# A change to a kernel

A Trainium2 kernel in Tile. Each change is traced through the code before it is run; then its result is given, and at the end why.

## The inputs

From the reference program:

~~~python
D_MODEL = 1024
BATCH = 1
SEQ = 1024
DEPTH = 2
DEC_BATCH = 8
DEC_SEQ = 4
PAST_LEN = 256
PAGE_SIZE = 128
N_EVEN = (DEPTH + 1) // 2
N_ODD = DEPTH // 2
D_A = D_MODEL // 2
N_BLK_A = 8
CONV_W = 4
RG_C = 8.0
DH_B = 64
H_B = (D_MODEL // 2) // DH_B
W_B = H_B * DH_B
DIL_PATTERNS = ((128, 1), (512, 4), (2048, 16))
WIN_MAX = 2048
DH_C = 64
H_C = (D_MODEL // 2) // (2 * DH_C)
W_C = H_C * 2 * DH_C
DK_D = 128
DV_D = 128
H_D = (D_MODEL // 2) // DV_D
W_DK = H_D * DK_D
W_D = H_D * DV_D
CHUNK_D = 16
N_BUCKETS = 32
T5_MAX_DIST = 2048
N_BIAS = H_B
Q_BLK = 128
IN_AB = 2 * D_A + 4 * W_B
OUT_AB = D_A + W_B
IN_CD = 4 * W_C + 2 * W_DK + 2 * W_D
OUT_CD = W_C + W_D
EPS = 1e-6
NEG = -1e30
kernel_name = 'hawk_longnet_diff_hgrn2_hybrid_step'
~~~

The reference program's inputs, by name, type and shape:

~~~text
x_prompt: float32 [1, 1024, 1024]
x_sample: float32 [8, 4, 1024]
state_conv_a: float32 [1, 8, 3, 512]
state_h_a: float32 [1, 8, 512]
cache_win_k: float32 [1, 8, 256, 8, 64]
cache_win_v: float32 [1, 8, 256, 8, 64]
cache_k_c: float32 [1, 20, 128, 4, 128]
cache_v_c: float32 [1, 20, 128, 4, 128]
state_s_d: float32 [1, 8, 4, 128, 128]
page_table: int32 [8, 2]
norm_g: float32 [2, 1024]
norm_final: float32 [1024]
rel_bias: float32 [32, 8]
w_in_ab: float32 [1, 1024, 3072]
conv_w_a: float32 [1, 4, 512]
conv_b_a: float32 [1, 512]
w_r_a: float32 [1, 8, 64, 64]
b_r_a: float32 [1, 8, 64]
w_i_a: float32 [1, 8, 64, 64]
b_i_a: float32 [1, 8, 64]
lam_a: float32 [1, 512]
w_out_ab: float32 [1, 1024, 1024]
w_in_cd: float32 [1, 1024, 4096]
lam_c: float32 [1, 4, 64]
subln_c: float32 [1, 128]
lb_d: float32 [2, 512]
gnorm_d: float32 [1, 128]
w_out_cd: float32 [1, 1024, 1024]
~~~

## The kernel

This version passes the check below. Parts that the changes do not touch are left out, as marked.

~~~python
import math
from contextlib import ExitStack
import numpy as np
import concourse.bass as bass
import concourse.tile as tile
from concourse import mybir
F32 = mybir.dt.float32
F32R = mybir.dt.float32r
I32 = mybir.dt.int32
U32 = mybir.dt.uint32
AF = mybir.ActivationFunctionType
ALU = mybir.AluOpType
PSUM = bass.MemoryType.PSUM
DRAM = bass.MemoryType.DRAM
P = 128
D = 1024
KC = D // P
SEQ = 1024
NB = 8
TS = 4
NS = NB * TS
NT = SEQ + NS
# ... lines 23 to 25 left out
TT = [(128 * i, 128) for i in range(8)] + [(SEQ, NS)]
NEG = -1e30
EPS = 1e-6
LAM_INIT = 0.8 - 0.6 * math.exp(-0.3)
LL = 1152
# ... lines 31 to 42 left out
def _constants():
    f = np.float32
    delta = 1023 - np.arange(LL)
    oh = np.zeros((32, LL), f)
    oh[_bucket(delta), np.arange(LL)] = 1
    cnt = (delta <= 128).astype(int) + ((delta % 4 == 0) & (delta <= 512)) + ((delta % 16 == 0) & (delta <= 2048))
    cnt = np.where(delta >= 0, cnt, 0)
    lb = np.where(cnt > 0, np.log(np.maximum(cnt, 1)), NEG).astype(f)
    lc = np.where(delta >= 0, 0, NEG).astype(f)
    line = np.ascontiguousarray(np.broadcast_to(np.stack([lb, lc])[None], (8, 2, LL)).astype(f))
# ... lines 53 to 68 left out
    csel = np.zeros((P, 2), f)
# ... lines 70 to 81 left out
class Trunk:
    def __init__(self, tc, I, O):
        self.tc, self.nc, self.I, self.O = tc, tc.nc, I, O
        self.n = 0
        self.ph = ""
        self.early = {}
# ... lines 88 to 94 left out
    def T(self, pool, shape, dt, tag, **kw):
        return pool.tile(shape, dt, tag=tag, name=self.nm(tag), **kw)
    def setup(self):
        nc, I = self.nc, self.I
        cp = self.cp
        T = self.T
        self.ident = T(cp, [P, P], F32, "ident")
        nc.sync.dma_start(self.ident, I["c_ident"])
        self.ones_r = T(cp, [P, P], F32R, "ones")
        self.ones = self.ones_r.bitcast(F32)
        nc.vector.memset(self.ones, 1.0)
        self.eps = T(cp, [P, 1], F32, "eps")
        nc.vector.memset(self.eps, EPS)
    def setup_a_load(self, sp):
        nc, I, T, cp = self.nc, self.I, self.T, self.cp
        self.flip = T(cp, [P, P], F32, "flip")
        nc.sync.dma_start(self.flip, I["c_flip"])
        if True:
            rows = T(sp, [46, P], F32, "rows")
            r = 0
            pos = {}
            def load(name, ap, n):
                nonlocal r
                nc.sync.dma_start(rows[r:r + n, :], ap)
                pos[name] = r
                r += n
            load("conv_w", I["conv_w_a"].rearrange("o t (j p) -> (o t j) p", p=P), 16)
            load("conv_b", I["conv_b_a"].rearrange("o (j p) -> (o j) p", p=P), 4)
            load("b_r", I["b_r_a"].rearrange("o (j a) d -> (o j) (a d)", a=2), 4)
            load("b_i", I["b_i_a"].rearrange("o (j a) d -> (o j) (a d)", a=2), 4)
            load("lam", I["lam_a"].rearrange("o (j p) -> (o j) p", p=P), 4)
            load("lb", I["lb_d"].rearrange("o (j p) -> (o j) p", p=P), 8)
            load("subln", I["subln_c"], 1)
            load("gnorm", I["gnorm_d"], 1)
            self.pos = pos
            st_rows = T(sp, [32, 512], F32, "st_rows")
# ... lines 131 to 202 stand in the diff
        nc.sync.dma_start(oh, I["c_oh"])
# ... lines 204 to 219 stand in the diff
        return self.tpsum() if self.ph == "a" and self.npj % 2 else self.T(self.ps_p, [P, 512], F32, "pj")
    def tpsum(self):
        return self.T(self.ps_t, [P, 512], F32, "tp")
    def line_ap(self, m, off, dims):
        ln = self.lines[m][0]
        return bass.AP(ln.tensor, ln.offset + off, dims)
    def rms(self, pool, ss, log):
        for o in self.rms_steps(pool, ss, log):
            pass
        return o
    def rms_steps(self, pool, ss, log=True, eng=None):
        nc = self.nc
        n = ss.shape[1]
        s = self.T(pool, [P, 4, n], F32, "nrm")
        rows = ss.shape[0]
        v, r, u, o = (s[:rows, i] for i in range(4))
        eng = eng or nc.vector
        eng.tensor_scalar(v, ss, 1.0 / D, EPS, ALU.mult, ALU.add)
        yield o
        if log:
            nc.scalar.activation(u, v, AF.Ln)
            yield o
            nc.scalar.activation(r, u, AF.Exp, scale=-0.5)
            yield o
        else:
            nc.scalar.activation(u, v, AF.Sqrt)
            nc.vector.reciprocal(r, u)
        eng.tensor_tensor(u, r, r, ALU.mult)
        yield o
        if eng is nc.gpsimd:
            eng.tensor_tensor(u, u, v, ALU.mult)
            yield o
            eng.tensor_scalar(u, u, -0.5, 1.5, ALU.mult, ALU.add)
            yield o
            eng.tensor_tensor(o, u, r, ALU.mult)
            yield o
            return
        nc.vector.scalar_tensor_tensor(u, u, -0.5, v, ALU.mult, ALU.mult)
        yield o
        nc.vector.scalar_tensor_tensor(o, u, 1.5, r, ALU.add, ALU.mult)
        yield o
    def norm_rows(self, pool, x, rows, g, out):
        nc = self.nc
        ss = self.T(pool, [P, 1], F32, "nss")[:rows]
        nc.scalar.activation(out[:rows], x[:rows], AF.Square, accum_out=ss)
        r = self.rms(pool, ss, False)
        nc.vector.scalar_tensor_tensor(out[:rows], x[:rows], r, g[:rows], ALU.mult, ALU.mult)
    def norm_last(self, pool, x, g, out, store):
        nc = self.nc
        halves = slice(0, D // 2), slice(D // 2, D)
        ss = self.T(pool, [P, 2], F32, "nss2")
# ... lines 271 to 293 left out
    def to_xt(self, xn, rows, t0, pools=None):
# ... lines 295 to 304 left out
    def gain(self, pool, ap_row, tag):
        g = self.T(pool, [P, D], F32, tag)
        self.nc.sync.dma_start(g, bass.AP(ap_row.tensor, ap_row.offset, [[0, P], [1, D]]))
        return g
# ... lines 309 to 322 left out
    def spend(self, engine, cost, after=0.0):
# ... lines 324 to 326 left out
        self.ops, self.late, self.units = {}, [], 0.0
# ... lines 328 to 331 left out
        for _ in self.projection(*jobs):
            pass
    def projection(self, *jobs):
# ... lines 335 to 340 left out
        for t0, n in BLKS:
            for (hi, lo), (_, _, evac) in zip(ws, jobs):
                ps = self.pj()
                xh_, xl_ = self.xt(t0, n)
                for k in range(KC):
                    xh, xl = xh_[:, k], xl_[:, k]
# ... lines 347 to 378 left out
    def later(self, dt, f, key=None):
        self.late.append((self.clk["pe"] + dt, f, key))
        self.late.sort(key=lambda x: x[0])
# ... lines 382 to 395 left out
    def qkv(self, w, cols, outs, j, split):
        nc, T = self.nc, self.T
# ... lines 398 to 401 left out
        V = T(self.ap_, [P, 8, split, 2, P // split], F32R, "V")
# ... lines 403 to 418 left out
        Q = []
# ... lines 420 to 461 left out
        self.ops[j] = (Q, Kh, Kl, V, ready)
    def qk_pair(self, w, cols, outs, j, V):
        nc, T = self.nc, self.T
        cv, cq, ck = cols
        (kp, ks_), _ = outs
        Q, K = (T(self.ap_, [P, 2, SEQ], F32R, x) for x in ("Q2", "K2"))
# ... lines 468 to 494 left out
        self.ops[j] = (Q, K, V, ready)
# ... lines 496 to 500 left out
        nc, T = self.nc, self.T
        nk = P * (qb + 1)
        st = T(self.ap_, [P, 6], F32, "sst")
# ... lines 504 to 523 left out
    def score_steps(self, j, bts, qb, prs):
        nc, T = self.nc, self.T
        nk = P * (qb + 1)
        box = []
        def segment(s):
            Q, K, _, _ = self.ops[j]
# ... lines 530 to 568 left out
        nc, T = self.nc, self.T
        pt = self.tpsum()
# ... lines 571 to 577 left out
        ph = T(self.ap_, [P, 512], F32R, "PH")
# ... lines 579 to 586 left out
        nc, T = self.nc, self.T
# ... lines 588 to 616 left out
        nc, T = self.nc, self.T
# ... lines 618 to 667 left out
        rows, held = [0.0] * len(order), {}
# ... lines 669 to 716 left out
        for _ in fill:
            pass
    def sample_attn(self, m, load_k, load_v, is_c):
        nc, T, tc = self.nc, self.T, self.tc
        sp = self.sp
# ... lines 722 to 742 left out
        bs, bn, pr = sc1[:, 2688:2944], sc1[:, 2944:3008].rearrange("p (g s) -> p g s", g=2), sc1[:, 3008:3296]
        wx, per, most = (16, 4, 2048) if is_c else (32, 2, 1536)
        rows = 2 * wx
        def at(g, f, b):
# ... lines 747 to 749 left out
        left = most + 8 * rows
# ... lines 751 to 759 left out
        for g in range(2):
            sc = T(self.ps_s, [P, 512], F32, "sc")
# ... lines 762 to 825 left out
        for g in range(2):
# ... lines 827 to 832 left out
            for b4 in range(4):
# ... lines 834 to 836 left out
                before = rows * (b4 % per)
                ob = banks[b4 // per][:before + rows]
                for hf in range(2):
                    for v in parts(vr[:, hf]):
                        o = at(g, hf, b4)
                        nc.tensor.matmul(ob, sc2[:, o - before:o + rows], v, start=False, stop=(hf == 1),
                                         skip_group_check=True)
                    yield
            out = T(self.ps_v, [P, 512], F32, "pv")
            ev = T(self.wp, [P, 2, 512], F32, "wraw")
            for q, ob in enumerate(banks):
                nc.scalar.copy(ev[:, q], ob)
# ... lines 849 to 853 left out
            else:
                for a in range(2):
                    r = slice(64 * a, 64 * a + 64)
                    nc.vector.tensor_copy(self.ys[r, :, 16 * g:16 * g + 16].rearrange("p j (q x) -> p j q x", q=2),
                                          out[r, :128].rearrange("p (q j a x) -> p j q a x", q=2, j=4, a=2)[:, :, :, a])
    def jobs_a(self, j, w):
        nc = self.nc
        XP = SEQ + 3 + NB * 7
        xp = self.T(self.tp_, [P, XP], F32, "xp")
        xs = xp[:, SEQ + 3:].rearrange("p (b r) -> p b r", b=NB)
        def evac(ps, t0, n):
            m = min(n, SEQ - t0)
# ... lines 866 to 872 stand in the diff
        pc, pos = self.pc, self.pos
        nc.gpsimd.memset(xp[:, 0:3], 0.0)
        nc.gpsimd.tensor_copy(xs[:, :, 0:3], self.stA[:, j, 0:24].rearrange("p (b r) -> p b r", b=NB))
        cs = self.cs[:, j]
        nc.gpsimd.tensor_copy(cs[:, 0:3], xp[:, SEQ:SEQ + 3])
        nc.gpsimd.tensor_copy(cs[:, 3:27].rearrange("p (b r) -> p b r", b=NB), xs[:, :, 4:7])
        xc = T(pool, [P, NT], F32, "xc")
        cw = [pc[:, pos["conv_w"] + 4 * t + j:pos["conv_w"] + 4 * t + j + 1] for t in range(4)]
        cb = pc[:, pos["conv_b"] + j:pos["conv_b"] + j + 1]
        xcs = xc[:, SEQ:].rearrange("p (b t) -> p b t", b=NB)
        for o, i in ((xc[:, :SEQ], lambda t: xp[:, t:t + SEQ]), (xcs, lambda t: xs[:, :, t:t + 4])):
            nc.vector.tensor_scalar(o, i(0), cw[0], cb, ALU.mult, ALU.add)
            for t in range(1, 4):
                nc.vector.scalar_tensor_tensor(o, i(t), cw[t], o, ALU.mult, ALU.add)
        return xc
    def mixer_a(self, j, bw, xc):
        nc, T, pool = self.nc, self.T, self.tq_
        pc, pos = self.pc, self.pos
        cs = self.cs[:, j]
        gt = []
        for which, bname in ((0, "b_r"), (1, "b_i")):
            g = T(pool, [P, NT], F32, f"gate{which}")
            for t0, n in BLKS:
                ps = T(self.ps_s, [P, 512], F32, "sc")
                nc.tensor.matmul(ps[:, :n], bw[:, which, j], xc[:, t0:t0 + n], start=True, stop=True)
                nc.scalar.activation(g[:, t0:t0 + n], ps[:, :n], AF.Sigmoid, bias=pc[:, pos[bname] + j:pos[bname] + j + 1])
            gt.append(g)
        r, gi = gt
        th = T(pool, [P, NT], F32, "th")
        aa = T(pool, [P, NT], F32, "aa")
        nc.scalar.activation(th, r, AF.Tanh, scale=self.sp8[:, 0, j:j + 1])
        nc.scalar.activation(aa, r, AF.Exp, scale=self.sp8[:, 1, j:j + 1])
# ... lines 905 to 925 left out
    def gate(self, w, c0, pool, tag, tanh):
        g, job = self.gate_job(w, c0, pool, tag, tanh)
        self.project(job)
        return g
    def gate_job(self, w, c0, pool, tag, tanh):
        nc = self.nc
        g = self.T(pool, [P, NT], F32, tag)
        def evac(ps, t0, n):
            o = g[:, t0:t0 + n]
            if tanh:
                nc.scalar.activation(o, ps, AF.Tanh, scale=0.5)
                nc.vector.scalar_tensor_tensor(o, o, 1.0, ps, ALU.add, ALU.mult)
            else:
                nc.scalar.activation(o, ps, AF.Sigmoid)
                nc.vector.tensor_tensor(o, o, ps, ALU.mult)
        return g, (w, c0, evac)
# ... lines 942 to 950 left out
    def operands(self, early, halves, i):
        nc = self.nc
        t0, rows = TT[i]
# ... lines 954 to 961 left out
        def space():
            return early.tile([P, 4, P], F32, tag="yin", name=self.nm("yin"), bufs=2)[:, :, :rows]
# ... lines 964 to 966 left out
        def rest():
# ... lines 968 to 974 left out
    def out_proj(self, early, pool, ws, halves, resid, sink, steps, new_xt, first):
        nc, T = self.nc, self.T
        order = list(range(KC)) if halves[0] is not None else [4, 5, 6, 7, 0, 1, 2, 3]
        for i in (0, 1, 2, 3, 4, 5, 6, 8, 7):
# ... lines 979 to 988 left out
            if i:
                yh, yl, rest = self.operands(early, halves, i)
            else:
                yh, yl, rest = first
            rest()
            for n in range(2):
# ... lines 995 to 1008 left out
                if yl is None:
                    rest = T(self.wp, [P, D], F32, "wraw")[:rows, :512]
# ... lines 1011 to 1013 left out
    def head_norm(self, o, blocks, gcol, pool, tag):
        nc, T = self.nc, self.T
        for i, g in enumerate(blocks):
            t0, t1 = g[0][0], g[-1][0] + g[-1][1]
            sq = T(pool, [P, t1 - t0 if tag != "t32" else NT], F32, tag)[:, :t1 - t0]
# ... lines 1019 to 1028 left out
        nc, T = self.nc, self.T
        sq = T(pool, [P, NT], F32, "hsq")
# ... lines 1031 to 1048 left out
        nc.scalar.activation(sq, sq, AF.Exp, scale=-0.5)
        nc.vector.scalar_tensor_tensor(o, o, self.gnh, sq, ALU.mult, ALU.mult)
    def head_norm_sample(self, o, gcol, pool):
        nc, T = self.nc, self.T
        sq = T(pool, [P, 4, NS], F32, "shn")
        flat = sq.rearrange("p j x -> p (j x)")
        nc.scalar.activation(sq, o, AF.Square)
        ps = T(self.ps_s, [P, 512], F32, "sc")
# ... lines 1057 to 1061 left out
        nc, T, pool = self.nc, self.T, self.tp_
# ... lines 1063 to 1071 left out
        V = T(pool, [P, 9, P], F32, "VD")
# ... lines 1073 to 1094 left out
        self.ops[j] = q, qa, kk, V, tot, ready
# ... lines 1096 to 1114 left out
    def mixer_d(self, j, y):
        nc, T, pool = self.nc, self.T, self.tp_
        CH = 8
        qs = 0.5 * 128 ** -0.5
        q, qa, kk, V, tot, ready = self.ops[j]
        att = T(pool, [P, CH, P], F32, "att")
        atS = T(pool, [NS, NS], F32, "atS")
        at = [ready[0] + 1.2]
# ... lines 1123 to 1200 left out
        for g in range(2):
            acc = None
            for i in range(4):
# ... lines 1204 to 1221 left out
                S = S2
# ... lines 1223 to 1272 left out
        for _ in fill:
            pass
    def run(self, ctx):
        nc, tc, T, I, O = self.nc, self.tc, self.T, self.I, self.O
        self.cp = ctx.enter_context(tc.tile_pool(name="const", bufs=1))
        self.dp = ctx.enter_context(tc.tile_pool(name="scratch", bufs=1, space=DRAM))
        self.ps_p = ctx.enter_context(tc.tile_pool(name="ps_p", bufs=2, space=PSUM))
        self.ps_s = ctx.enter_context(tc.tile_pool(name="ps_s", bufs=3, space=PSUM))
        self.ps_t = ctx.enter_context(tc.tile_pool(name="ps_t", bufs=2, space=PSUM))
        self.ps_v = ctx.enter_context(tc.tile_pool(name="ps_v", bufs=1, space=PSUM))
        self.xp = ctx.enter_context(tc.tile_pool(name="xt", bufs=1))
        self.X = {}
        for part in range(2):
            self.new_xt(part)
        wp = ctx.enter_context(tc.tile_pool(name="w", bufs=2))
        class Weights:
            def tile(s, shape, dt, tag, name):
                return wp.tile(shape, dt, tag=tag, name=name, bufs=3 if tag == "wraw" else 2)
        self.wp = Weights()
        x1d = T(self.dp, [NT, D], F32, "x1d")
        yd = [T(self.dp, [4, P, NT], F32, f"yd{i}") for i in range(2)]
        def xrow(i):
            t0, rows = TT[i]
            return I["x_prompt"][0, t0:t0 + rows] if i < 8 else I["x_sample"].rearrange("b t d -> (b t) d")
        self.ph = "n"
        self.grow = T(self.wp, [P, D], F32, "wraw")[0:1]
        nc.scalar.dma_start(self.grow, I["norm_g"][0:1, :])
        nc.scalar.preload_act_table_set("natural_log_exp_and_others")
        stA = ExitStack()
        self.yp = stA.enter_context(tc.tile_pool(name="tAy", bufs=2))
        self.tp_ = stA.enter_context(tc.tile_pool(name="tAx", bufs=2))
# ... lines 1304 to 1310 stand in the diff
            nc.scalar.dma_start(x1d[t0:t0 + rows], x1[:rows])
            self.to_xt(xn, rows, t0)
        with ExitStack() as st:
            sample = self.phase_b(st)
            self.ph = "o"
            self.finish_layer(I["w_out_ab"][0], (yd[0], None), I["norm_g"][1], xrow, sink0, sample, None, True)
        self.phase_d(yd[1])
        def sink1(i, t0, rows, x2, xn, c=slice(0, D)):
            nc.sync.dma_start(O["y_p"][t0:t0 + rows, c] if i < 8 else O["y_s"], xn[:rows])
        with ExitStack() as st:
            sample = self.phase_c(st)
            self.ph = "p"
            self.finish_layer(I["w_out_cd"][0], (None, yd[1]), I["norm_final"],
                              lambda i: x1d[TT[i][0]:TT[i][0] + TT[i][1]], sink1, sample, self.sublnS, False)
    def normed(self, pool, xrow, jobs):
        nc, T, I = self.nc, self.T, self.I
        w, early = I["w_in_ab"][0], {}
        ss = T(pool, [P, 9], F32, "ss")
        nc.gpsimd.memset(ss, 1.0)
        ops, at = [], {}
        lat = 0.15
        rank = 0
        def op(name, engine, cost, deps, f):
# ... lines 1334 to 1353 stand in the diff
        load_x(3)
        load_w(1)
# ... lines 1356 to 1361 stand in the diff
        def square(i):
            sq = self.T(pool, [P, D], F32, "sq", bufs=1)
            nc.scalar.activation(sq[:TT[i][1]], xs[i][:TT[i][1]], AF.Square, accum_out=ss[:TT[i][1], i:i + 1])
        g = [T(self.ps_v, [P, 512], F32, "pv"), T(self.ps_s, [P, 512], F32, "sc")]
        def gain(h):
            nc.tensor.matmul(g[h], self.ones[0:1, :], self.grow[:, 512 * h:512 * h + 512], start=True, stop=True)
        idle = T(self.ps_s, [P, 512], F32, "sc")
# ... lines 1369 to 1388 stand in the diff
            def step(steps=steps, i0=i0, i1=i1):
                o = next(steps)
                for i in range(i0, i1):
                    rt[i] = o[:, i - i0:i - i0 + 1]
            e = small[0]
# ... lines 1394 to 1407 stand in the diff
                        vals[i, h] = pt.rearrange("p (i t) -> p i t", i=4)[:, :, :rows]
                    def high(i=i, h=h, t0=t0, rows=rows):
                        nc.scalar.copy(self.xt(t0, rows)[0][:, 4 * h:4 * h + 4, :], vals[i, h])
                    def low(i=i, h=h, t0=t0, rows=rows):
# ... lines 1412 to 1427 stand in the diff
            for jb, (_, _, evac) in enumerate(jobs):
                bank = []
                for k in range(KC):
                    def products(k=k, jb=jb, t0=t0, m=m, bank=bank):
                        if k == 0:
                            bank.append(T(self.ps_p, [P, 512], F32, "pj")[:, :m])
                        hi, lo = early[jb]
                        xh, xl = (x[:, k] for x in self.xt(t0, m))
                        nc.tensor.matmul(bank[0], hi[:, k], xh, start=(k == 0), stop=False)
                        nc.tensor.matmul(bank[0], lo[:, k], xh, start=False, stop=False)
                        nc.tensor.matmul(bank[0], hi[:, k], xl, start=False, stop=(k == KC - 1))
# ... lines 1439 to 1461 stand in the diff
    def finish_layer(self, w_out, halves, gain, resid, sink, sample, norm, new_xt):
        with ExitStack() as ph:
            o1 = ph.enter_context(self.tc.tile_pool(reuse_waits="tile", name=self.nm("o"), bufs=1))
            op = ph.enter_context(self.tc.tile_pool(reuse_waits="tile", name=self.nm("o"), bufs=1))
            o2 = ph.enter_context(self.tc.tile_pool(reuse_waits="tile", name=self.nm("ob"), bufs=2))
            ws = {}
            for k in range(KC):
                kk = k if halves[0] is not None else (k + 4) % KC
                ws[kk] = self.out_weight(o1 if k < 5 else op, w_out, kk, k > 3 or k % 2)
                if k == 4:
                    first = self.operands(op, halves, 0)
            steps = self.sample_part(o2, sample, norm)
            g = self.gain(op, gain, "gain")
            def done(i, t0, rows, x1):
                xn = self.T(op, [P, D], F32, "xn")
                if i == 7 and not new_xt:
                    return self.norm_last(o2, x1, g, xn, lambda c: sink(i, t0, rows, x1[:, c], xn[:, c], c))
                self.norm_rows(o2, x1, rows, g, xn)
                sink(i, t0, rows, x1, xn)
            self.out_proj(op, o2, ws, halves, resid, done, steps, new_xt, first)
    def phase_a(self, yd, ph, first):
        nc, tc, T, I, O = self.nc, self.tc, self.T, self.I, self.O
        self.ph = "a"
        w = I["w_in_ab"][0]
        if True:
            self.tq_ = ph.enter_context(tc.tile_pool(name="tA", bufs=2))
            one = ph.enter_context(tc.tile_pool(name="tA1", bufs=1))
            bw = T(one, [P, 2, 4, P], F32, "bw")
# ... lines 1490 to 1492 left out
                for a in range(2):
                    nc.sync.dma_start(bw[64 * a:64 * a + 64, which, :, 64 * a:64 * a + 64], wv[a])
            self.cs = T(self.cp, [P, 4, 36], F32, "cs")
            chunks = [first]
            xc = self.conv_a(0, *first[2:4])
            sp = ph.enter_context(tc.tile_pool(name="setup2", bufs=1))
            with tc.manual_schedule(engines={mybir.EngineType.PE}):
                for j in range(4):
                    if j < 3:
                        chunks.append(self.jobs_a(j + 1, w))
                        self.project(chunks[j + 1][0])
# ... lines 1504 to 1512 stand in the diff
                    nc.gpsimd.tensor_tensor(y, y, chunks[j][4], ALU.mult)
                    nc.sync.dma_start(yd[j], y)
    def ends_a(self):
        nc, O, T = self.nc, self.O, self.T
        pt = T(self.ps_s, [P, 512], F32, "sc")
        for j in range(4):
            nc.tensor.transpose(pt[:36, P * j:P * j + P], self.cs[:, j], self.ident)
        rows = T(self.ap_, [P, 512], F32, "kst")[:36]
        nc.scalar.copy(rows, pt[:36])
        nc.sync.dma_start(O["conv_a_p"], rows[0:3])
        nc.sync.dma_start(O["conv_a_s"], rows[3:27])
        nc.sync.dma_start(O["h_a_p"], rows[27:28])
        nc.sync.dma_start(O["h_a_s"], rows[28:36])
    def open_attention(self, st):
        self.sm = st.enter_context(self.tc.tile_pool(name=self.nm("y"), bufs=1))
        self.Y = self.T(self.sm, [P, 2, SEQ], F32, "Y")
        self.ys = self.T(self.sm, [P, 4, NS], F32, "ys")
        self.yraw, self.yb = (self.T(self.dp, [2, P, SEQ], F32, f"{self.ph}y{i}") for i in range(2))
    def attention(self, m, w, cq, ck, cv, cg, kname, vname, split, groups, norm):
        nc, T, O = self.nc, self.T, self.O
        y = self.Y
        with ExitStack() as ph:
# ... lines 1535 to 1538 left out
            else:
                self.qS, self.kS = self.stA, self.cs[:, :, :NS]
# ... lines 1541 to 1544 left out
            early = ph.enter_context(self.tc.tile_pool(name=self.nm("at"), bufs=2))
            outer = ph.enter_context(self.tc.tile_pool(name=self.nm("at"), bufs=2))
            late = ph.enter_context(self.tc.tile_pool(name=self.nm("at"), bufs=2))
            bufs = {"Q2": 3 - m, "K2": 2, "Kh": 3, "Kl": 2, "Pr": 1 + m, "t32": 3 - m, "P0": 1, "P1": 1, "sst": 8, "pvt": 1, "hn": 1, "kst": 2}
# ... lines 1549 to 1557 left out
            def fill():
                for j in range(1, 4):
                    yield from proj(j)
                for j in range(4):
                    g, job = self.gate_job(w, cg + P * j, self.ap_, "t32", True)
# ... lines 1563 to 1582 left out
            def after(j):
# ... lines 1584 to 1589 left out
                def half(i):
# ... lines 1591 to 1594 left out
                    def rest():
# ... lines 1596 to 1625 left out
        self.sp = pool
# ... lines 1627 to 1632 left out
        nc, tc, T, I, O = self.nc, self.tc, self.T, self.I, self.O
        self.ph = "b"
# ... lines 1635 to 1641 left out
    def phase_c(self, st):
        nc, tc, T, I, O = self.nc, self.tc, self.T, self.I, self.O
        self.ph = "c"
# ... lines 1645 to 1652 left out
        def gather(name):
            src = I[name][0].rearrange("n p h d -> (n p) (h d)")
            def load(b, t):
                for hf in range(2):
                    i = 2 * b + hf
                    nc.gpsimd.indirect_dma_start(t[:, hf], None, src, bass.IndirectOffsetOnAxis(ap=idx[:, i:i + 1], axis=0))
# ... lines 1659 to 1662 left out
        nc, tc, T, I, O = self.nc, self.tc, self.T, self.I, self.O
        self.ph = "d"
# ... lines 1665 to 1693 left out
                def evac(ps, t0, n):
                    g = T(self.tp_, [P, 416], F32, "g")[:, :n]
                    nc.scalar.activation(g, ps, AF.Tanh, scale=0.5)
                    nc.vector.scalar_tensor_tensor(g, g, 1.0, ps, ALU.add, ALU.mult)
                    nc.vector.tensor_tensor(y[:, j, t0:t0 + n], y[:, j, t0:t0 + n], g, ALU.mult)
# ... lines 1699 to 1716 left out
def build(nc, inputs):
    arrays, I, O = {}, {}, {}
    for name, a in list(inputs.items()) + list(_constants().items()):
        a = np.ascontiguousarray(a)
        arrays[f"in_{name}_dram"] = a
        I[name] = nc.dram_tensor(f"in_{name}_dram", a.shape, mybir.dt.from_np(a.dtype), kind="ExternalInput").ap()
# ... lines 1723 to 1735 left out
~~~

## The check

Each version is built for the chip and then run in the instruction-level simulator with its race detector on. The run must end, and the outputs must be finite and agree with the reference within bounds. A version can fail by a data race, a semaphore race, a deadlock, NaN or inf, wrong values, a read of memory that it has not written, or a refusal by the build. The simulator fills memory that was never written with NaN and refuses most reads of bytes that still belong to an earlier tile. Tile gives a tile its slot at its first write; tiles of one tag take their slots in the order in which the code first writes them, while other ready work may be reordered; a deadlock over slots is found when the kernel is built.

## Change 1, to the kernel above

~~~diff
--- before.py
+++ after.py
@@ -131,72 +131,78 @@
             nc.sync.dma_start(st_rows[0:24], I["state_conv_a"].rearrange("o b r c -> (o b r) c"))
             nc.sync.dma_start(st_rows[24:32], I["state_h_a"].rearrange("o b c -> (o b) c"))
             self.rows, self.st_rows = rows, st_rows
-    def setup_a(self):
-        nc, I, T, cp = self.nc, self.I, self.T, self.cp
+            self.lc = T(sp, [P, 4, 64], F32, "lc")
+            nc.sync.dma_start(self.lc, bass.AP(I["lam_c"].tensor, 0, [[0, P], [64, 4], [1, 64]]))
+            self.csel = T(sp, [P, 2], F32, "csel")
+            nc.sync.dma_start(self.csel, I["c_csel"])
+    def setup_a(self, sp, idle):
+        nc, T, cp = self.nc, self.T, self.cp
         pos, rows, st_rows, r = self.pos, self.rows, self.st_rows, 42
-        with ExitStack() as st:
-            sp = st.enter_context(self.tc.tile_pool(name="setup", bufs=1))
-            self.pc = T(cp, [P, 46], F32, "pc")
-            pt = self.tpsum()
-            nc.tensor.transpose(pt[:, :r], rows[:r], self.ident[:r, :r])
-            nc.vector.tensor_copy(self.pc[:, :r], pt[:, :r])
-            self.stA = T(cp, [P, 4, 32], F32, "stA")
-            pt = self.tpsum()
-            for j in range(4):
-                nc.tensor.transpose(pt[:, 32 * j:32 * j + 32], st_rows[:, P * j:P * j + P], self.ident[:32, :32])
-            nc.vector.tensor_copy(self.stA.rearrange("p j c -> p (j c)"), pt[:, :128])
-            lam = self.pc[:, pos["lam"]:pos["lam"] + 4]
-            w = T(sp, [P, 8, 4], F32, "w")
-            nc.vector.tensor_scalar(w[:, 0], lam, -1.0, 0.0, ALU.mult, ALU.max)
-            nc.vector.tensor_scalar(w[:, 1], lam, -1.0, None, ALU.mult)
-            nc.vector.tensor_tensor(w[:, 1], w[:, 1], lam, ALU.min)
-            nc.scalar.activation(w[:, 2], w[:, 1], AF.Exp)
-            nc.vector.tensor_scalar(w[:, 3], w[:, 2], 1.0, None, ALU.add)
-            nc.scalar.activation(w[:, 4], w[:, 3], AF.Ln)
-            nc.vector.tensor_scalar(w[:, 5], w[:, 3], -1.0, 1e-30, ALU.add, ALU.max)
-            nc.vector.reciprocal(w[:, 6], w[:, 5])
-            nc.vector.tensor_tensor(w[:, 4], w[:, 4], w[:, 6], ALU.mult)
-            nc.vector.tensor_scalar(w[:, 7], w[:, 3], 1.0, None, ALU.is_equal)
-            nc.vector.tensor_tensor(w[:, 4], w[:, 4], w[:, 7], ALU.max)
-            nc.vector.tensor_tensor(w[:, 2], w[:, 2], w[:, 4], ALU.mult)
-            self.sp8 = T(cp, [P, 2, 4], F32, "sp8")
-            nc.vector.tensor_tensor(w[:, 0], w[:, 0], w[:, 2], ALU.add)
-            nc.vector.tensor_scalar(self.sp8[:, 0], w[:, 0], 8.0, None, ALU.mult)
-            nc.vector.tensor_scalar(self.sp8[:, 1], w[:, 0], -8.0, None, ALU.mult)
-    def setup_b(self, sp):
-        nc, I, T, cp, pos = self.nc, self.I, self.T, self.cp, self.pos
-        lb0 = self.pc[:, pos["lb"]:pos["lb"] + 4]
-        lb1 = self.pc[:, pos["lb"] + 4:pos["lb"] + 8]
+        V, A = nc.vector, nc.scalar
+        self.pc = pc = T(cp, [P, 46], F32, "pc")
+        self.stA = T(cp, [P, 4, 32], F32, "stA")
+        self.sp8 = T(cp, [P, 2, 4], F32, "sp8")
         self.lb = T(cp, [P, 3, 4], F32, "lb")
+        self.nlam = T(cp, [P, 1], F32, "nlam")
+        self.crow = T(cp, [P, 1], F32, "crow")
+        self.gnh = T(cp, [P, 1], F32, "gnh")
+        self.sublnS = T(cp, [P, 1], F32, "sublnS")
+        w = T(sp, [P, 8, 4], F32, "w")
         v = T(sp, [P, 4, 4], F32, "v")
-        nc.vector.tensor_tensor(v[:, 0], lb0, lb1, ALU.max)
-        nc.vector.tensor_tensor(v[:, 1], lb0, v[:, 0], ALU.subtract)
-        nc.vector.tensor_tensor(v[:, 2], lb1, v[:, 0], ALU.subtract)
-        nc.scalar.activation(v[:, 1:3], v[:, 1:3], AF.Exp)
-        nc.vector.tensor_tensor(v[:, 0], v[:, 1], v[:, 2], ALU.add)
-        nc.vector.reciprocal(v[:, 3], v[:, 0])
-        nc.vector.tensor_tensor(self.lb[:, 0], v[:, 2], v[:, 3], ALU.mult)
-        nc.vector.tensor_scalar(self.lb[:, 1], self.lb[:, 0], -0.5, 0.5, ALU.mult, ALU.add)
-        nc.vector.tensor_scalar(self.lb[:, 2], self.lb[:, 0], 0.5, -0.5, ALU.mult, ALU.add)
-        nc.vector.tensor_scalar(self.lb[:, 0], self.lb[:, 0], 0.5, 0.5, ALU.mult, ALU.add)
-        lc = T(sp, [P, 4, 64], F32, "lc")
-        nc.sync.dma_start(lc, bass.AP(I["lam_c"].tensor, 0, [[0, P], [64, 4], [1, 64]]))
         pr = T(sp, [P, 2, 64], F32, "pr")
         s2 = T(sp, [P, 2], F32, "s2")
-        nc.vector.tensor_tensor(pr[:, 0], lc[:, 0], lc[:, 1], ALU.mult)
-        nc.vector.tensor_tensor(pr[:, 1], lc[:, 2], lc[:, 3], ALU.mult)
-        nc.vector.tensor_reduce(s2, pr, mybir.AxisListType.X, ALU.add)
-        nc.scalar.activation(s2, s2, AF.Exp)
-        self.nlam = T(cp, [P, 1], F32, "nlam")
-        nc.vector.scalar_tensor_tensor(self.nlam, s2[:, 1:2], -LAM_INIT, s2[:, 0:1], ALU.add, ALU.subtract)
-        csel = T(sp, [P, 2], F32, "csel")
-        nc.sync.dma_start(csel, I["c_csel"])
-        self.crow = T(cp, [P, 1], F32, "crow")
-        nc.vector.scalar_tensor_tensor(self.crow, csel[:, 1:2], self.nlam, csel[:, 0:1], ALU.mult, ALU.add)
-        self.gnh = T(cp, [P, 1], F32, "gnh")
-        nc.vector.tensor_scalar(self.gnh, self.pc[:, pos["gnorm"]:pos["gnorm"] + 1], 0.5, None, ALU.mult)
-        self.sublnS = T(cp, [P, 1], F32, "sublnS")
-        nc.vector.tensor_scalar(self.sublnS, self.pc[:, pos["subln"]:pos["subln"] + 1], 1.0 - LAM_INIT, None, ALU.mult)
+        lam = pc[:, pos["lam"]:pos["lam"] + 4]
+        lb0 = pc[:, pos["lb"]:pos["lb"] + 4]
+        lb1 = pc[:, pos["lb"] + 4:pos["lb"] + 8]
+        bank = [idle[:, P:]]
+        def turn():
+            nc.tensor.transpose(bank[0][:, :r], rows[:r], self.ident[:r, :r])
+            for j in range(4):
+                nc.tensor.transpose(bank[0][:, 128 + 32 * j:160 + 32 * j], st_rows[:, P * j:P * j + P], self.ident[:32, :32])
+        lc, csel, lb = self.lc, self.csel, self.lb
+        first = [
+            ("pe", turn),
+            ("dve", lambda: V.tensor_copy(pc[:, :r], bank[0][:, :r])),
+            ("dve", lambda: V.tensor_copy(self.stA.rearrange("p j c -> p (j c)"), bank[0][:, 128:256])),
+            ("dve", lambda: V.tensor_scalar(w[:, 1], lam, -1.0, None, ALU.mult)),
+            ("dve", lambda: V.tensor_tensor(w[:, 1], w[:, 1], lam, ALU.min)),
+            ("act", lambda: A.activation(w[:, 2], w[:, 1], AF.Exp)),
+            ("dve", lambda: V.tensor_tensor(v[:, 0], lb0, lb1, ALU.max)),
+            ("dve", lambda: V.tensor_tensor(v[:, 1], lb0, v[:, 0], ALU.subtract)),
+            ("dve", lambda: V.tensor_tensor(v[:, 2], lb1, v[:, 0], ALU.subtract)),
+            ("dve", lambda: V.tensor_scalar(w[:, 3], w[:, 2], 1.0, None, ALU.add)),
+            ("act", lambda: A.activation(v[:, 1:3], v[:, 1:3], AF.Exp)),
+            ("act", lambda: A.activation(w[:, 4], w[:, 3], AF.Ln)),
+            ("dve", lambda: V.tensor_tensor(pr[:, 0], lc[:, 0], lc[:, 1], ALU.mult)),
+            ("dve", lambda: V.tensor_tensor(pr[:, 1], lc[:, 2], lc[:, 3], ALU.mult)),
+            ("dve", lambda: V.tensor_reduce(s2, pr, mybir.AxisListType.X, ALU.add)),
+            ("act", lambda: A.activation(s2, s2, AF.Exp)),
+        ]
+        rest = [
+            lambda: V.tensor_scalar(w[:, 0], lam, -1.0, 0.0, ALU.mult, ALU.max),
+            lambda: V.tensor_scalar(w[:, 5], w[:, 3], -1.0, 1e-30, ALU.add, ALU.max),
+            lambda: V.reciprocal(w[:, 6], w[:, 5]),
+            lambda: V.tensor_tensor(w[:, 4], w[:, 4], w[:, 6], ALU.mult),
+            lambda: V.tensor_scalar(w[:, 7], w[:, 3], 1.0, None, ALU.is_equal),
+            lambda: V.tensor_tensor(w[:, 4], w[:, 4], w[:, 7], ALU.max),
+            lambda: V.tensor_tensor(w[:, 2], w[:, 2], w[:, 4], ALU.mult),
+            lambda: V.tensor_tensor(w[:, 0], w[:, 0], w[:, 2], ALU.add),
+            lambda: V.tensor_scalar(self.sp8[:, 0], w[:, 0], 8.0, None, ALU.mult),
+            lambda: V.tensor_scalar(self.sp8[:, 1], w[:, 0], -8.0, None, ALU.mult),
+            lambda: V.tensor_tensor(v[:, 0], v[:, 1], v[:, 2], ALU.add),
+            lambda: V.reciprocal(v[:, 3], v[:, 0]),
+            lambda: V.tensor_tensor(lb[:, 0], v[:, 2], v[:, 3], ALU.mult),
+            lambda: V.tensor_scalar(lb[:, 1], lb[:, 0], -0.5, 0.5, ALU.mult, ALU.add),
+            lambda: V.tensor_scalar(lb[:, 2], lb[:, 0], 0.5, -0.5, ALU.mult, ALU.add),
+            lambda: V.tensor_scalar(lb[:, 0], lb[:, 0], 0.5, 0.5, ALU.mult, ALU.add),
+            lambda: V.scalar_tensor_tensor(self.nlam, s2[:, 1:2], -LAM_INIT, s2[:, 0:1], ALU.add, ALU.subtract),
+            lambda: V.scalar_tensor_tensor(self.crow, csel[:, 1:2], self.nlam, csel[:, 0:1], ALU.mult, ALU.add),
+            lambda: V.tensor_scalar(self.gnh, pc[:, pos["gnorm"]:pos["gnorm"] + 1], 0.5, None, ALU.mult),
+            lambda: V.tensor_scalar(self.sublnS, pc[:, pos["subln"]:pos["subln"] + 1], 1.0 - LAM_INIT, None, ALU.mult),
+        ]
+        return first, rest
+    def setup_b(self, sp):
+        nc, I, T, cp = self.nc, self.I, self.T, self.cp
         oh = T(sp, [32, LL], F32, "oh")
         rb = T(sp, [32, 8], F32, "rb")
         lm = T(sp, [8, 2, LL], F32, "lm")
@@ -204,16 +210,16 @@
         nc.sync.dma_start(rb, I["rel_bias"])
         nc.sync.dma_start(lm, I["c_line"])
         self.lines = []
-        def lines():
-            for o in range(0, LL, 384):
-                pt = T(self.ps_v, [P, 512], F32, "pv") if o == 0 else self.tpsum()
-                nc.tensor.matmul(pt[:8, :384], rb, oh[:, o:o + 384], start=True, stop=True)
+        def lines(o):
+            pt = T(self.ps_v, [P, 512], F32, "pv")
+            nc.tensor.matmul(pt[:8, :384], rb, oh[:, o:o + 384], start=True, stop=True)
+            for m in range(2):
+                nc.vector.tensor_tensor(lm[:, m, o:o + 384], pt[:8, :384], lm[:, m, o:o + 384], ALU.add)
+            if o + 384 == LL:
                 for m in range(2):
-                    nc.vector.tensor_tensor(lm[:, m, o:o + 384], pt[:8, :384], lm[:, m, o:o + 384], ALU.add)
-            for m in range(2):
-                ln = T(self.dp, [8, LL], F32, f"line{m}")
-                nc.sync.dma_start(ln, lm[:, m])
-                self.lines.append(ln)
+                    ln = T(self.dp, [8, LL], F32, f"line{m}")
+                    nc.sync.dma_start(ln, lm[:, m])
+                    self.lines.append(ln)
         return lines
     def pj(self):
         self.npj += 1
@@ -866,7 +872,11 @@
             nc.scalar.copy(xp[:, 3 + t0:3 + t0 + m], ps[:, :m])
             if m < n:
                 nc.scalar.copy(xs[:, :, 3:7], ps[:, m:n].rearrange("p (b t) -> p b t", b=NB))
-        gg, job = self.gate_job(w, 512 + P * j, self.yp, "gg", False)
+        if self.ph == "n":
+            gg = self.T(self.yp, [P, NT], F32, "gg")
+            job = w, 512 + P * j, lambda ps, t0, n: nc.scalar.copy(gg[:, t0:t0 + n], ps)
+        else:
+            gg, job = self.gate_job(w, 512 + P * j, self.yp, "gg", False)
         return (w, P * j, evac), job, xp, xs, gg
     def conv_a(self, j, xp, xs):
         nc, T, pool = self.nc, self.T, self.tq_
@@ -1304,7 +1314,6 @@
         first = self.jobs_a(0, I["w_in_ab"][0])
         with tc.tile_pool(name="pre", bufs=2) as pre:
             self.normed(pre, xrow, first[:2])
-            self.setup_a()
         self.phase_a(yd[0], stA, first)
         stA.close()
         def sink0(i, t0, rows, x1, xn):
@@ -1334,20 +1343,20 @@
             ops.append((name, engine, cost, deps, f, rank))
         xs = [pool.tile([P, D], F32, tag="x", name=self.nm("x"), bufs=9) for _ in TT]
         xn, rt, xg, vals = {}, {}, {}, {}
-        t = 1.68
-        def load(name, f, cost=1.46):
+        t = 1.75
+        def load(name, f, cost=1.4):
             nonlocal t
             f()
             t += cost
             at[name] = t + 0.85
         def load_x(i):
-            load(f"x{i}", lambda: nc.sync.dma_start(xs[i][:TT[i][1]], xrow(i)), 1.46 if i < 8 else 0.36)
+            load(f"x{i}", lambda: nc.sync.dma_start(xs[i][:TT[i][1]], xrow(i)), 1.5 if i < 8 else 0.4)
         def load_w(i):
             early[i] = self.T(self.wp, [P, KC, P], F32, "wraw")
-            load(f"w{i}", lambda: nc.sync.dma_start(early[i], w[:, jobs[i][1]:jobs[i][1] + P].rearrange("(k p) c -> p k c", p=P)))
+            load(f"w{i}", lambda: nc.sync.dma_start(early[i], w[:, jobs[i][1]:jobs[i][1] + P].rearrange("(k p) c -> p k c", p=P)), 2.2)
         load_x(0)
         load("id", self.setup, 0.18)
-        at["grow"] = 3.0
+        at["grow"] = 3.4
         load_x(1)
         load_w(0)
         load_x(2)
@@ -1356,6 +1365,8 @@
         for i in range(4, 9):
             load_x(i)
         self.setup_a_load(pool)
+        at["small"] = 24.0
+        at.update(x0=4.1, id=4.1, x1=6.3, w0=9.3, x2=10.3, x3=11.7, w1=13.8, x4=14.8, x5=16.2, x6=17.6, x7=18.8, x8=19.3)
         def tile(i):
             rows = TT[i][1]
             xn[i] = pool.tile([P, D], F32, tag="xn", name=self.nm("xn"), bufs=3)[:rows]
@@ -1369,20 +1380,19 @@
         def keep_up(n):
             for _ in range(n):
                 nc.tensor.matmul(idle[:, :P], self.ones, self.ones, start=True, stop=True)
-        op("idle0", "pe", 2.0, [], lambda: keep_up(5))
-        op("gb0", "pe", 1.7, ["grow"], lambda: gain(0))
-        op("gb1", "pe", 1.3, ["gb0"], lambda: gain(1))
-        op("idle1", "pe", 1.7, ["gb1"], lambda: keep_up(8))
+        rank = -3
+        op("gb0", "pe", 1.85, ["grow"], lambda: gain(0))
+        op("gb1", "pe", 1.85, ["gb0"], lambda: gain(1))
         def scaled(i):
             rows, r = TT[i][1], rt[i]
             tile(i)
             for h in range(2):
                 c = slice(512 * h, 512 * h + 512)
                 nc.vector.scalar_tensor_tensor(xn[i][:, c], xs[i][:rows, c], r[:rows], g[h][:rows], ALU.mult, ALU.mult)
-        for i0, i1 in ((0, 1), (1, 2), (2, 4), (4, 5), (5, 7), (7, 9)):
-            rank = i0 - 0.0
+        for i0, i1 in [(i, i + 1) for i in range(7)] + [(7, 9)]:
+            rank = i0 - 1.5
             for i in range(i0, i1):
-                op(f"sq{i}", "act", 1.1, [f"x{i}"], lambda i=i: square(i))
+                op(f"sq{i}", "act", 1.2, [f"x{i}"], lambda i=i: square(i))
             before = [f"sq{i}" for i in range(i0, i1)]
             small = ("dve", nc.vector) if i0 < 2 else ("pool", nc.gpsimd)
             steps = self.rms_steps(pool, ss[:, i0:i1], eng=small[1])
@@ -1394,14 +1404,15 @@
             for n, e in enumerate((e, "act", "act", e, e, e) + ((e,) if e == "pool" else ())):
                 op(f"r{i0}.{n}", e, 0.2 if e == "act" else 0.16, before, step)
                 before = [f"r{i0}.{n}"]
+            rank = i0 - 0.5
             for i in range(i0, i1):
-                op(f"xn{i}", "dve", 1.25, before + ["gb1"], lambda i=i: scaled(i))
+                op(f"xn{i}", "dve", 1.4, before + ["gb1"], lambda i=i: scaled(i))
             for i in range(i0, i1):
                 rank = i
                 t0, rows = TT[i]
                 for h in range(2):
                     def turn(i=i, h=h, rows=rows):
-                        pt = self.tpsum() if h == 0 else T(self.ps_s, [P, 512], F32, "sc")
+                        pt = T(self.ps_s, [P, 512], F32, "sc") if (2 * i + h) % 3 == 2 else self.tpsum()
                         for n in range(4):
                             c = 4 * h + n
                             nc.tensor.transpose(pt[:, P * n:P * n + rows], xn[i][:, P * c:P * c + P], self.ident[:rows, :rows])
@@ -1412,16 +1423,26 @@
                         hi, lo = (x[:, 4 * h:4 * h + 4, :] for x in self.xt(t0, rows))
                         nc.vector.tensor_tensor(lo, vals[i, h], hi.bitcast(F32), ALU.subtract)
                     s = 1.0 if i < 8 else 0.3
-                    op(f"t{i}{h}", "pe", 0.43 * s, [f"xn{i}", "id"] + ([f"xl{i - 2 - h}{h}"] if i >= 2 + h else []), turn)
+                    op(f"t{i}{h}", "pe", 0.43 * s, [f"xn{i}", "id"] + ([f"xl{(2 * i + h - 3) // 2}{(2 * i + h - 3) % 2}"] if 2 * i + h >= 3 else []), turn)
                     op(f"xh{i}{h}", "act", 0.48 * s, [f"t{i}{h}"], high)
                     op(f"xl{i}{h}", "dve", 0.61 * s, [f"xh{i}{h}"], low)
             if i0 < 2:
-                rank = (-0.5, 2.5)[i0]
+                rank = (0.5, 2.5)[i0]
                 hi, lo = (T(self.wp, [P, KC, P], F32R, x) for x in ("whi", "wlo"))
                 op(f"wh{i0}", "act", 0.95, [f"w{i0}"], lambda hi=hi, raw=early[i0]: nc.scalar.copy(hi, raw))
-                op(f"wl{i0}", "pool", 2.31, [f"wh{i0}"],
+                op(f"wl{i0}", "pool", 2.4, [f"wh{i0}"],
                    lambda hi=hi, lo=lo, raw=early[i0]: nc.gpsimd.tensor_tensor(lo, raw, hi.bitcast(F32), ALU.subtract))
                 early[i0] = hi, lo
+        rank = 25
+        first, rest = self.setup_a(pool, idle)
+        before = ["small"]
+        for n, (e, f) in enumerate(first):
+            op(f"su{n}", e, {"pe": 0.6, "act": 0.22, "dve": 0.18}[e], before, f)
+            before = [f"su{n}"]
+        rank = 30
+        for n, f in enumerate(rest):
+            op(f"sv{n}", "dve", 0.18, before, f)
+            before = [f"sv{n}"]
         before, n, rank = [], 0, 20
         for b, (t0, m) in enumerate(BLKS):
             tiles = [i for i in range(9) if t0 <= TT[i][0] < t0 + m]
@@ -1439,23 +1460,36 @@
                     op(f"p{n}.{k}", "pe", 3 * m / 2200, before + [f"xl{i}{k // 4}" for i in tiles] + [f"wl{jb}"]
                        + ([f"e{n - 2}"] if n >= 2 else []), products)
                     before = [f"p{n}.{k}"]
-                op(f"e{n}", "act", m / 1200 + (0.4 if jb else 0.1), before + (["r7.2"] if jb else []), lambda evac=evac, bank=bank, t0=t0, m=m: evac(bank[0], t0, m))
+                op(f"e{n}", "act", m / 1200 + 0.1, before, lambda evac=evac, bank=bank, t0=t0, m=m: evac(bank[0], t0, m))
                 n += 1
         dma = set(at)
-        busy = {e: [] for e in ("act", "dve", "pool", "pe")}
-        plan = []
-        for name, e, cost, deps, f, _ in sorted(ops, key=lambda o: o[5]):
-            s = max([0.0] + [at[d] + (0.0 if d in dma or e == 'pe' and d[0] == 'p' else lat) for d in deps])
-            for a, b in busy[e]:
-                c = cost
-                if s + c <= a + 1e-6:
-                    break
-                s = max(s, b)
-            c = cost
-            busy[e].append((s, s + c))
-            busy[e].sort()
-            at[name] = s + c
+        engines = ("act", "dve", "pool", "pe")
+        busy = {e: [] for e in engines}
+        free = dict.fromkeys(engines, 0.0)
+        plan, left = [], sorted(ops, key=lambda o: o[5])
+        while left:
+            best = None
+            for e in engines:
+                for o in left:
+                    if o[1] == e and all(d in at for d in o[3]):
+                        s = max([free[e]] + [at[d] + (0.0 if d in dma or e == "pe" and d[0] == "p" else lat) for d in o[3]])
+                        if best is None or (s, o[5]) < best[:2]:
+                            best = s, o[5], o
+            s, _, o = best
+            name, e, cost, _, f, _ = o
+            left.remove(o)
+            busy[e].append((s, s + cost))
+            free[e] = at[name] = s + cost
             plan.append((s, len(plan), name, f))
+        warm, free = 10.8, 1.0
+        for s, e in busy["pe"]:
+            if free < warm:
+                k = int((s - free - 0.1) / 0.43)
+            else:
+                k = int((s - free - 0.25) / 0.22)
+            if k > 0:
+                plan.append((free, len(plan), "idle", lambda k=k: keep_up(k)))
+            free = e
         with self.tc.manual_schedule(engines={getattr(mybir.EngineType, e) for e in ("PE", "Activation", "DVE", "Pool")}):
             for s, _, name, f in sorted(plan, key=lambda x: x[:2]):
                 f()
@@ -1504,9 +1538,14 @@
                         after = self.conv_a(j + 1, *chunks[j + 1][2:4])
                     if j == 0:
                         lines = self.setup_b(sp)
-                    if j == 2:
-                        lines()
+                    if j:
+                        lines(384 * (j - 1))
                     y = self.mixer_a(j, bw, xc)
+                    if j == 0:
+                        g = chunks[0][4]
+                        sg = T(one, [P, NT], F32, "sg")
+                        nc.scalar.activation(sg, g, AF.Sigmoid)
+                        nc.gpsimd.tensor_tensor(g, g, sg, ALU.mult)
                     if j < 3:
                         self.project(chunks[j + 1][1])
                         xc = after
~~~

### Trace

1. The hunks in order.
- `setup_a_load` adds SBUF tiles `lc` and `csel` with DMAs. `setup_a` returns op lists `first` and `rest`, transposes into `idle[:, P:]` (a tag "sc" bank), and takes over the lambda, lb and nlam work.
- `setup_b` keeps only `oh`, `rb` and `lm`; `lines(o)` handles one 384-column piece in tag "pv".
- `jobs_a` in phase "n" stores the raw gate in `gg`.
- `run` drops the call `self.setup_a()`.
- `normed`: new arrival times; square and norm groups become 0,1,…,6 singly plus (7,9); turns rotate over "tp","tp","sc"; setup ops are added; a greedy planner replaces the gap filler; `keep_up` fills PE gaps.
- `phase_a`: `lines` runs at j=1..3; sigmoid through `sg` at j=0.

2. Setup arithmetic. `w[:, 1]` is -lam, then min with lam; `w[:, 2]` is its Exp, `w[:, 3]` adds 1, `w[:, 4]` is Ln. `rest` then forms `w[:, 5]` to `w[:, 7]`, `w[:, 0]` and `sp8` in the old order. `v[:, 1:3]` is exponentiated before `v[:, 0]` is overwritten by the sum. `s2` is exponentiated before `nlam`; `nlam` precedes `crow`. Each op depends on the one before through `before = [f"su{n}"]` and `[f"sv{n}"]`, so emission keeps that order. The row count 16+4+4+4+4+8+1+1 is 42, matching `r`. The values agree with the old code.

3. Does `keep_up` damage the setup transposes in the same bank? `keep_up` writes `idle[:, :P]`; `turn` writes columns 128..169 and 256..383. A `start=True` matmul clears bits over the bank, not data, as the Trainium skill's PSUM page states; the transposes do not accumulate. PE against the DVE read is one tile, which Tile orders. Closed.

4. Turn banks. For n=2i+h, residues 0 and 1 mod 3 use "tp" (2 slots), residue 2 uses "sc" (3 slots, two held by `g[1]` and `idle`). The dependency on `xl` of n-3 means one outstanding turn per residue, at most two in "tp" and one in "sc". The freeing `xl` is always emitted first. Closed.

5. Gate of chunk 0. `self.ph = "n"` stands before `jobs_a(0, ...)`, so raw values go to `gg`. At j=0 `sg` is the sigmoid and GpSimd multiplies `g` by it, before `y` is multiplied by `chunks[j][4]`. Operands are in SBUF, legal for GpSimd. `lines` is called with 0, 384, 768; 768+384=1152 equals `LL`, so both `line` tiles are stored. Closed. Space: `sg` adds 4224 bytes while `setup2` sheds about 1.6 KiB; lines that hold some of the other `tA` tags are left out, so no total can be formed.

6. The smaller groups make eight `rms_steps` generators instead of six. Each takes `s = self.T(pool, [P, 4, n], F32, "nrm")` at its first `next`, in pool "pre" with `bufs=2`. The tile is held from `r{i0}.0` until `xn{i}` has read `r`. Can a third group's `r.0` be planned on Pool ahead of the steps that free a slot? The planner knows nothing of "nrm", so its times must be worked out.

7. Times, with lat 0.15.
- PE: gb0 3.40–5.25, gb1 5.40–7.25.
- ACT: sq0 4.10–5.30, r0.1 5.76–5.96, r0.2 6.11–6.31, sq1 6.31–7.51.
- DVE: r0.5 ends 7.24; xn0 7.40–8.80; r1.0 8.80–8.96.
- ACT: r1.1 9.11–9.31, wh0 9.31–10.26, r1.2 10.26–10.46, xh00 to 10.94, xh01 to 11.42, sq2 11.42–12.62, sq3 12.62–13.82.
- Pool: wl0 10.41–12.81, r2.0 12.81–12.97, r3.0 13.97–14.13.
- DVE: xl00 11.09–11.70, r1.5 to 11.86, xl01 to 12.47, xn1 12.47–13.87.

Groups 0 and 1 have their `xn` planned before r2.0 and r3.0, so slots turn over properly up to here. After r3.0 both slots belong to groups 2 and 3.

8. Continuing.
- ACT: r2.1 13.82–14.02. At 14.02 r2.2 is ready only at 14.17 and r3.1 at 14.28, while wh1 (w1 at 13.8) starts at 14.02 and ends 14.97. r2.2 14.97–15.17. Then xh10 to 15.65 and xh11 to 16.13 (rank 1), r3.1 16.13–16.33. r3.2 is ready at 16.48, so sq4 (x4 at 14.8) starts at 16.33 and ends 17.53.
- Pool: wl1 is ready at 14.97+0.15=15.12; r2.3 at 15.17+0.15=15.32. wl1 has the smaller start and holds Pool 15.12–17.52. r2.3 17.52–17.68.
- At 17.68 Pool's candidates: r2.4 at 17.68+0.15=17.83; r3.3 at 17.88, after r3.2 17.53–17.73; r4.0 at 17.53+0.15=17.68.

The test `(s, o[5]) < best[:2]` compares start before rank, so r4.0 is placed between r2.3 and r2.4.

9. Emission: `sorted(plan, key=lambda x: x[:2])` runs `f()` in that order inside `manual_schedule` with Pool listed. r4.0's first write is `eng.tensor_scalar(v, ss, ...)` into a third live "nrm" tile. Both slots are held: group 2 still needs r2.4, r2.5, r2.6 and xn2, group 3 needs r3.3 onward. All those r steps are Pool instructions behind r4.0. r4.0 waits for a slot, and the slot waits for work queued behind r4.0 on the same engine. The setup ops begin at 24.0, and up to here the projections occupy only PE, where no step of these groups runs, so neither shifts these times.

10. Could PE fillers or other tags alter this? Fillers are appended after planning and leave Pool's order alone. "x" has 9 slots and "xn" 3, with xn0 and xn1 the only ones written so far; no tag supplies another "nrm" slot. The margin between r4.0 and r2.4 is 0.15, far beyond rounding.

11. Weighing: arithmetic, PSUM rotation, gate and line pieces close. The "nrm" slot cycle is fixed by the planned Pool order and met while the kernel is built, before any output exists. The one assumption is that `manual_schedule` keeps the written order on Pool, as its name and the plan imply. The forecast is a deadlock over the two "nrm" slots, with r4.0 ahead of r2.4.

Verdict before the run: it deadlocks (chance of passing: 8 in 100).

### Result

The version deadlocked.

~~~text
DeadlockException: Deadlock detected!
Tile nnrm_66_277 (needed by I-278, InstTensorScalarPtr from kernel.py::243) is waiting for a slot of tag 'nrm' of pool 'pre' (bufs=2); all of that tag's slots are held by nnrm_60_231, nnrm_61_234.
Tile awhi_106_670 (needed by I-672, InstTensorCopy from kernel.py::326) is waiting for a slot of tag 'whi' of pool 'w' (bufs=2); all of that tag's slots are held by nwhi_34_150, nwhi_36_152.
Tile awraw_156_1048 (needed by I-1049, InstDMACopy from kernel.py::317) is waiting for a slot of tag 'wraw' of pool 'w' (bufs=3); all of that tag's slots are held by awraw_105_668, awraw_128_815, awraw_136_906.
If the tiles on a line above must be live at the same time, raise bufs= for their tag or give some of them another tag.
  line 1772, in kernel: arrays = build(nc, inputs)
  line 1764, in build: with tile.TileContext(nc) as tc:
~~~

## Trying a fix

Steps 6 to 9 found this fault. The tile nnrm_66_277, needed by I-278, is r4.0's; nnrm_60_231 and nnrm_61_234 belong to groups 2 and 3. The whi and wraw lines are likely later work stuck behind it. One slot per norm group frees r4.0 under any planned order.

~~~diff
--- before.py
+++ after.py
@@ -234,8 +234,8 @@
             pass
         return o
-    def rms_steps(self, pool, ss, log=True, eng=None):
+    def rms_steps(self, pool, ss, log=True, eng=None, **kw):
         nc = self.nc
         n = ss.shape[1]
-        s = self.T(pool, [P, 4, n], F32, "nrm")
+        s = self.T(pool, [P, 4, n], F32, "nrm", **kw)
         rows = ss.shape[0]
         v, r, u, o = (s[:rows, i] for i in range(4))
@@ -1396,5 +1396,5 @@
             before = [f"sq{i}" for i in range(i0, i1)]
             small = ("dve", nc.vector) if i0 < 2 else ("pool", nc.gpsimd)
-            steps = self.rms_steps(pool, ss[:, i0:i1], eng=small[1])
+            steps = self.rms_steps(pool, ss[:, i0:i1], eng=small[1], bufs=8)
             def step(steps=steps, i0=i0, i1=i1):
                 o = next(steps)
~~~

Eight groups take eight slots, so no "nrm" write waits for another group; other callers keep their pool's count. The largest tile is 32 bytes per partition, so six more slots add 192 bytes. The three "xn" slots seem to turn over: xn6 needs t31, which needs xl20, planned ahead of it on DVE. The remaining risks are a hidden slot cycle later in the plan and the space for "sg", whose total rests on left-out lines. Chance of passing: 80 in 100.

The patched version passed the check.

The pass confirms that eight slots end the "nrm" deadlock, that no second slot cycle stops the build, and that the space holds; the patched version was not run on a chip. The patch cures the fault: each of the eight groups has its own tile whatever the planned order. It gives up 192 bytes per partition and nothing of the change. That the message's holders are groups 2 and 3 is read from the plan, not printed.

## Why change 1 failed

The rule is the message's: tiles live at the same time need as many slots. It holds here because a slot's release depends on instructions that `manual_schedule` keeps in the planned order, and the planner's test `(s, o[5]) < best[:2]` knows nothing of slots. Before the change there were six groups, placed by rank with later ones taking only the time left free, and that order passed with two slots.

The build stops while the instructions are being ordered, so no program exists and nothing reaches a chip.

The trace in hindsight. Step 8 decided it: the planner puts r4.0 at 17.68, ahead of r2.4 at 17.83. Recounting steps 7 and 8 gives the same starts and ends, and 42 rows, 4224 bytes for `sg` and eight groups also hold. The deadlock bears out step 11's assumption that the planned Pool order is kept, though the message does not print that order. The message confirms step 10's answer that no other slot exists: the tag has two. Step 5 left the space open because it rests on left-out lines; the patched version's pass settles it, since it keeps `sg`.

To carry over. When a hand-written planner under `manual_schedule` changes group count or order, count the tiles of each tag live at once in the planned order against `bufs`, and look for a first write placed, on its engine, ahead of work that frees its slot or that the freeing work waits for.
